# A change to a kernel

A Trainium2 kernel in Tile. Each change is traced through the code before it is run; then its result is given, and at the end why.

## The inputs

From the reference program:

~~~python
D_MODEL = 1024
BATCH = 1
SEQ = 1024
DEPTH = 2
CHUNK = 64
Q_BLOCK = 128
N_MIXERS = 2
N_A = (DEPTH + 1) // 2
N_B = DEPTH // 2
MLA_HEADS = 8
MLA_NOPE = 128
MLA_ROPE = 64
MLA_V = 128
MLA_Q_RANK = 384
MLA_KV_RANK = 256
MLA_IN = MLA_Q_RANK + MLA_KV_RANK + MLA_ROPE
ROPE_THETA = 10000.0
DIFF_HEADS = 8
DIFF_HEAD_DIM = 64
DIFF_V = 2 * DIFF_HEAD_DIM
DIFF_IN = 3 * DIFF_HEADS * 2 * DIFF_HEAD_DIM
D_FF = -(-8 * D_MODEL // (3 * 256)) * 256
ALPHA = (2 * DEPTH) ** 0.25
BETA = (8 * DEPTH) ** -0.25
LN_EPS = 1e-5
RMS_EPS = 1e-6
NEG_BIG = -1e30
kernel_name = "hybrid_mla_diffattn_deepnorm_encoder"
_drawn_inputs = setup_inputs
def setup_inputs(seed: int = 0) -> dict:
    key = jax.random.key(seed)
    ks = jax.random.split(key, 24)
    n = jax.random.normal
    f = jnp.float32
    d = D_MODEL
    return {
        "x": n(ks[0], (BATCH, SEQ, d), f),
        "mla_w_in": n(ks[1], (N_A, d, MLA_IN), f) * d ** -0.5,
        "mla_g_q": 1.0 + 0.02 * n(ks[2], (N_A, MLA_Q_RANK), f),
        "mla_g_kv": 1.0 + 0.02 * n(ks[3], (N_A, MLA_KV_RANK), f),
        "mla_w_uq": n(ks[4], (N_A, MLA_Q_RANK, MLA_HEADS * (MLA_NOPE + MLA_ROPE)), f) * MLA_Q_RANK ** -0.5,
        "mla_w_ukv": n(ks[5], (N_A, MLA_KV_RANK, MLA_HEADS * (MLA_NOPE + MLA_V)), f) * MLA_KV_RANK ** -0.5,
        "mla_w_o": n(ks[6], (N_A, MLA_HEADS * MLA_V, d), f) * (MLA_HEADS * MLA_V) ** -0.5 * BETA,
        "diff_w_in": n(ks[7], (N_B, d, DIFF_IN), f) * d ** -0.5,
        "diff_lam_q1": 0.1 * n(ks[8], (N_B, DIFF_HEAD_DIM), f),
        "diff_lam_k1": 0.1 * n(ks[9], (N_B, DIFF_HEAD_DIM), f),
        "diff_lam_q2": 0.1 * n(ks[10], (N_B, DIFF_HEAD_DIM), f),
        "diff_lam_k2": 0.1 * n(ks[11], (N_B, DIFF_HEAD_DIM), f),
        "diff_g_sub": 1.0 + 0.02 * n(ks[12], (N_B, DIFF_V), f),
        "diff_w_o": n(ks[13], (N_B, DIFF_HEADS * DIFF_V, d), f) * (DIFF_HEADS * DIFF_V) ** -0.5 * BETA,
        "ln_mix_g": 1.0 + 0.02 * n(ks[14], (DEPTH, d), f),
        "ln_mix_b": 0.02 * n(ks[15], (DEPTH, d), f),
        "ffn_w_gu": n(ks[16], (DEPTH, d, 2 * D_FF), f) * d ** -0.5,
        "ffn_w_down": n(ks[17], (DEPTH, D_FF, d), f) * D_FF ** -0.5 * BETA,
        "ln_ffn_g": 1.0 + 0.02 * n(ks[18], (DEPTH, d), f),
        "ln_ffn_b": 0.02 * n(ks[19], (DEPTH, d), f),
    }
def setup_inputs(seed=0):
    import zlib
    import numpy as np
    out = dict(_drawn_inputs(seed))
    spreads = {}
    factors = {'mla_g_q': 8.0, 'mla_g_kv': 8.0, 'diff_lam_k1': 8.0, 'diff_lam_q2': 8.0, 'diff_g_sub': 8.0}
    for name, (base, spread) in spreads.items():
        noise = np.random.default_rng([zlib.crc32(name.encode()), seed]).standard_normal(out[name].shape)
        drawn = base * np.exp(spread * noise) if base else spread * noise
        out[name] = __import__('jax').numpy.asarray(drawn.astype(out[name].dtype))
    for name, factor in factors.items():
        out[name] = (out[name] * factor).astype(out[name].dtype)
    return out
~~~

## The kernel

This version passes the check below. Parts that the changes do not touch are left out, as marked.

~~~python
import itertools
import math
from contextlib import ExitStack
import concourse.bass as bass
import concourse.tile as tile
from concourse import mybir
from concourse._compat import with_exitstack
F32 = mybir.dt.float32
F32R = mybir.dt.float32r
AF = mybir.ActivationFunctionType
ALU = mybir.AluOpType
PSUM = bass.MemoryType.PSUM
DRAM = bass.MemoryType.DRAM
P = 128
S = 1024
D = 1024
NTB = S // P
KD = D // P
H = 8
RQ = 384
RKV = 256
NQ = RQ // P
NKV = RKV // P
ROPE = 64
DFF = 2816
NFF = DFF // P
ALPHA = 4.0 ** 0.25
LN_EPS = 1e-5
RMS_EPS = 1e-6
MLA_SCALE = float(192.0 ** -0.5)
LAMBDA_INIT = 0.8 - 0.6 * math.exp(-0.3)
BIGF = 3.0e38
PS_BUFS = (4, 2, 2)
PS_BUFS_A = (2, 3, 3)
PS_BUFS_B = (3, 2, 2, 1)
LAST_ORDER = (6, 7, 4, 5, 2, 3, 0, 1)
@with_exitstack
def trunk(
    ctx: ExitStack,
    tc: tile.TileContext,
    x,
    xt_in,
    w_in_a,
    w_a1,
    w_a2,
    g_q,
    g_kv,
    w_o_a,
    w_b_qk,
    w_b_v,
    lam_q1,
    lam_k1,
    lam_q2,
    lam_k2,
    g_sub,
    w_o_b,
    ln_mix_g,
    ln_mix_b,
    w_gu,
    w_dn,
    ln_ffn_g,
    ln_ffn_b,
    c_ident,
    c_cos,
    c_sin,
    c_krope,
    c_bias_a,
    c_bias_b,
    out,
):
    nc = tc.nc
    V, A, G, T = nc.vector, nc.scalar, nc.gpsimd, nc.tensor
    cp = ctx.enter_context(tc.tile_pool(name="cp", bufs=1))
    sp = ctx.enter_context(tc.tile_pool(name="sp", bufs=8))
    ident = cp.tile([P, P], F32, tag="ident", name="ident")
    ones = cp.tile([P, P], F32, tag="ones", name="ones")
    cst = cp.tile([P, 48], F32, tag="cst", name="cst")
    edge = ctx.enter_context(tc.tile_pool(name="edge", bufs=1, side="right"))
    late = edge.tile([P, 504], F32, tag="edge", name="edge")
    wp = ctx.enter_context(tc.tile_pool(name="wp", bufs=3))
    big = ctx.enter_context(tc.tile_pool(name="big", bufs=5))
    ps, ps_bufs, ps_stack = None, None, None
    def banks(name, bufs):
        nonlocal ps, ps_bufs, ps_stack
        if ps_stack is not None:
            ps_stack.close()
        ps_stack, ps_bufs = ExitStack(), bufs
        ps = ps_stack.enter_context(tc.tile_pool(name=name, bufs=1, space=PSUM, reuse_waits="tile"))
    banks("ps0", PS_BUFS_A)
    dr = ctx.enter_context(tc.tile_pool(name="dr", bufs=1, space=DRAM))
    V.memset(ones, 1.0 / P)
    mhalf = cst[:, 0:2]
    V.memset(mhalf, -0.5)
    eps_rms = cst[:, 8:9]
    V.memset(eps_rms, RMS_EPS)
    def f32(t):
        return t.bitcast(F32)
    def big_tile(name, dt=F32R):
        return big.tile([P, 2, 1024], dt, tag="big", name=name)
    def ps_s(name):
        return ps.tile([P, 512], F32, tag="s", bufs=ps_bufs[0], name=name)
    def ps_m(name):
        return ps.tile([P, 512], F32, tag="m", bufs=ps_bufs[1], name=name)
    def ps_t(name):
        return ps.tile([P, 512], F32, tag="t", bufs=ps_bufs[2], name=name)
    def ps_o(name):
        return ps.tile([P, 512], F32, tag="o", bufs=ps_bufs[3], name=name) if len(ps_bufs) > 3 else ps_m(name)
    def spin(n, name):
        t = ps_s(name)
        for i in range(n):
            T.matmul(t[:, :P], ones, ones, start=True, stop=True)
    def small(name, n=1):
        return sp.tile([P, 2], F32, tag="small", name=name, bufs=22)[:, :n]
    newest = {}
    def load_w(src, cols, name, hi=None, lo=None, eng=None, raw=None, after=()):
        if raw is None:
            raw = wp.tile([P, 1024], F32, tag="wr", bufs=2, name=f"r_{name}")
        nc.sync.dma_start(raw[:, :cols], src)
        if hi is None:
            hi = wp.tile([P, 1024], F32R, tag="wh", name=f"h_{name}")
            lo = wp.tile([P, 1024], F32R, tag="wl", name=f"l_{name}")
        i = A.copy(hi[:, :cols], raw[:, :cols])
        j = (eng or G).tensor_tensor(lo[:, :cols], raw[:, :cols], f32(hi[:, :cols]), ALU.subtract)
        for k, key in zip((i, j), after):
            behind(k.ins, newest[key])
        return hi, lo
    def mm3(ps_out, pairs):
        n = len(pairs)
        for i, (lh, ll, rh, rl) in enumerate(pairs):
            T.matmul(ps_out, lh, rh, start=(i == 0), stop=False)
            T.matmul(ps_out, lh, rl, start=False, stop=False)
            T.matmul(ps_out, ll, rh, start=False, stop=(i == n - 1))
    def tr(ps_out, in_):
        T.transpose(ps_out, in_, ident)
    def bcast_row(pool, src, n, name, tag, eng=None):
        t = pool.tile([P, n], F32, tag=tag, name=name, bufs=1)
        (eng or nc.gpsimd).dma_start(t, src.partition_broadcast(P))
        return t
    def behind(i, j):
        tc.add_manual_dep(
            i, j.name,
            mybir.DependencyInfo(mybir.DependencyClass.NoSync, mybir.DependencyReason.DATA),
            reason="kept in program order",
        )
    def layer_norm(z, sums, junk, y, g, b, name, dst, n=1):
        nmu = small(f"nmu_{name}", 2)
        V.tensor_scalar(nmu[:, 0:1], sums[:, 0:1], sums[:, 1:2], -1.0 / (32 * D), ALU.add, ALU.mult)
# ... lines 148 to 166 left out
    def to_xT(y, xT, tb, name, where):
        hf, c = tb // 4, (tb % 4) * P
        for kq in range(0, KD, 4):
            pt = where[kq // 4](f"xTp_{name}_{kq}")
            for k in range(4):
                tr(pt[:, k * P:(k + 1) * P], y[:, (kq + k) * P:(kq + k + 1) * P])
            pv = pt.rearrange("p (k t) -> p k t", k=4)
            hi = xT[0][hf][:, kq:kq + 4, c:c + P]
            lo = xT[1][hf][:, kq:kq + 4, c:c + P]
            A.copy(hi, pv)
            V.tensor_tensor(lo, pv, f32(hi), ALU.subtract)
    def new_xT(pool, name):
        t = {
            (p, hf): pool.tile([P, KD, 512], F32R, tag=f"xT{p}{hf}", name=f"xT{p}{hf}_{name}")
            for hf in range(2) for p in range(2)
        }
        return [[t[p, hf] for hf in range(2)] for p in range(2)]
    def softmax_block(lp, q_pass, s_bias, i, scale, name):
# ... lines 185 to 187 left out
        l = lp.tile([P, 1024], F32, tag="l", name=f"l_{name}")
        mx = BIGF
        for b in range(nb):
            s = ps_s(f"s_{name}_{b}")
            ks = slice(b * w, (b + 1) * w)
            for j, (lh, rh) in enumerate(q_pass):
                T.matmul(s[:, :w], lh, rh[:, ks], start=(j == 0), stop=(j == len(q_pass) - 1))
            bv = s_bias[:, 896 - P * i + b * w:896 - P * i + (b + 1) * w]
# ... lines 196 to 203 left out
    def transpose_block(ptp, pts, l, i, name):
        qc = (i % 2) * P
        for jq in range(i // 4 + 1):
# ... lines 207 to 211 left out
            for jp in range(2 * jq, 2 * jq + (nj + 1) // 2):
                n = min(2, i + 1 - 2 * jp)
                if i % 2 == 0:
                    pts[jp] = tuple(
                        ptp.tile([P, 2, 256], F32R, tag=f"pt{c}", name=f"pt{c}_{name}_{jp}") for c in "hl"
                    )
                src = pt[:, (jp % 2) * 256:(jp % 2) * 256 + n * P].rearrange("p (j q) -> p j q", j=n)
                hv, lv = (t[:, :n, qc:qc + P] for t in pts[jp])
                newest["hi"] = A.copy(hv, src).ins
                newest["lo"] = V.tensor_tensor(lv, src, f32(hv), ALU.subtract).ins
    def pv_group(pts, g, v_of, name):
        po = ps_o(f"o_{name}")
        nj = 2 * g + 2
        for j in range(nj):
            hi, lo = pts[j // 2]
            vh, vl = v_of(j)
            c = slice(P, 256) if j == nj - 1 else slice(0, 256)
            first, last = j == 0, j == nj - 1
            for a, b, st, sp_ in ((vh, hi, first, False), (vh, lo, False, False), (vl, hi, False, last)):
                T.matmul(po[:, c], a, b[:, j % 2, c], start=st, stop=sp_, skip_group_check=True)
        return po
    def attention(score, turn, mix, fill, la, hp):
# ... lines 234 to 236 left out
        for b in range(la):
            score(*blocks[b])
        for b, (h, i) in enumerate(blocks):
            if b and i % 2 == 0:
                mix(blocks[b - 1][0], blocks[b - 1][1] // 2)
# ... lines 242 to 249 left out
    def out_proj(side, w_o, o_dram, x_src, x_dst, lng, lnb, xo):
        with tc.tile_pool(name="op0", bufs=2, side=side, reuse_waits="tile") as pool:
# ... lines 252 to 254 left out
            for h in range(H):
# ... lines 256 to 259 left out
                elif h == 6:
                    t = pool.tile([P, 2, D], F32R, tag=f"wo{h}", name=f"wo0_{h}", bufs=1)
# ... lines 262 to 264 left out
            for tb in LAST_ORDER:
                nm = f"a0_{tb}"
                of = pool.tile([P, H, P], F32, tag="of", name=f"of_{nm}", bufs=2)
                src = o_dram[tb // 2][:, :, (tb % 2) * P:(tb % 2) * P + P]
                nc.sync.dma_start(of, src.rearrange("h p q -> p h q"))
                ot = pool.tile([P, 2, D], F32R, tag="oh", name=f"oh_{nm}").rearrange("p a (h q) -> p a h q", h=H)
                oh, ol = ot[:, 0], ot[:, 1]
                for hs in (slice(0, 4), slice(4, 8)):
                    i = A.copy(oh[:, hs], of[:, hs])
                    j = V.tensor_tensor(ol[:, hs], of[:, hs], f32(oh[:, hs]), ALU.subtract)
                    if prev is None:
                        behind(i.ins, newest["hi"])
                        behind(j.ins, newest["lo"])
                zy = pool.tile([P, 2, D], F32, tag="zy", name=f"zy_{nm}")
                z, y = zy[:, 0], zy[:, 1]
                nc.sync.dma_start(z, x_src[tb * P:(tb + 1) * P, :])
                sums = small(f"sum_{nm}", 2)
                junk = []
                for nh in range(2):
                    c = slice(nh * 512, nh * 512 + 512)
                    m = (ps_m if nh == 0 else ps_t)(f"zp_{nm}_{nh}")
                    junk.append(m)
                    mm3(m, [(oh[:, h, :], ol[:, h, :], wo[h][0][:, c], wo[h][1][:, c]) for h in range(H)])
# ... lines 288 to 290 left out
                if tb == LAST_ORDER[-1]:
                    y = big_tile(f"y_{nm}", F32)[:, 0]
                layer_norm(z, sums, junk, y, g, b, nm, x_dst[tb * P:(tb + 1) * P, :])
                if prev is not None:
                    raw_x(prev[1], xo, prev[0], f"a0_{prev[0]}")
                prev = (tb, y)
        return lambda: raw_x(prev[1], xo, prev[0], f"a0_{prev[0]}")
    class OutProj:
        HEADS = H - 2
        def __init__(self, side, w_dr, o_dram, o_here, x_src, x_dst, scale):
            self.st = ExitStack()
            self.pool = self.st.enter_context(tc.tile_pool(name="op1", bufs=2, side=side, reuse_waits="tile"))
# ... lines 303 to 307 left out
            for h in range(H):
                if h < self.HEADS:
                    t = self.pool.tile([P, 2, D], F32R, tag=f"wo{h}", name=f"wo1_{h}", bufs=1)
                    nc.sync.dma_start(f32(t), w_dr[h])
                    self.wo.append((t[:, 0], t[:, 1]))
                else:
                    t = [wp.tile([P, D], F32R, tag=f"w{p}", name=f"w{p}o1_{h}") for p in "hl"]
# ... lines 315 to 317 left out
        def of(self, tb):
            nm, n = f"a1_{tb}", self.HEADS
            of = self.pool.tile([P, n, P], F32, tag="of", name=f"of_{nm}")
            src = self.o_dram[tb // 2][:n, :, (tb % 2) * P:(tb % 2) * P + P]
            nc.sync.dma_start(of, src.rearrange("h p q -> p h q"))
            first = tb in LAST_ORDER[:2]
            if tb == LAST_ORDER[0]:
                hl = [wp.tile([P, D], F32R, tag=f"w{p}", name=f"o{p}_{nm}") for p in "hl"]
            elif first:
                t = self.pool.tile([P, 2, D], F32R, tag="oh", name=f"oh_{nm}", bufs=1)
                hl = [t[:, p] for p in range(2)]
            else:
                t = big_tile(f"oh_{nm}")
                hl = [t[:, p] for p in range(2)]
            self.oh[tb] = [t.rearrange("p (h q) -> p h q", h=H) for t in hl]
            self.split(tb, slice(0, n), of)
            if first:
                z = wp.tile([P, D], F32, tag="wr", name=f"z_{nm}", bufs=2)
                self.z[tb] = (z, z)
            else:
                zy = big_tile(f"zy_{nm}", F32)
                self.z[tb] = (zy[:, 0], zy[:, 1])
            nc.sync.dma_start(self.z[tb][0], self.x_src[tb * P:(tb + 1) * P, :])
            self.sums[tb] = small(f"sum_{nm}", 2)
        def split(self, tb, hs, o):
            oh, ol = (t[:, hs] for t in self.oh[tb])
            A.activation(oh, o, AF.Copy, scale=self.scale)
            V.scalar_tensor_tensor(ol, o, self.scale, f32(oh), ALU.mult, ALU.subtract)
        def product(self, tb, nh, heads, stop):
# ... lines 347 to 352 left out
            for h in heads:
                for a, w in ((oh, 0), (oh, 1), (ol, 0)):
                    T.matmul(
                        m, a[:, h, :], self.wo[h][w][:, c], start=(start and h == heads[0] and a is oh and w == 0),
                        stop=(stop and h == heads[-1] and a is ol), skip_group_check=True,
                    )
        def added(self, tb, nh, scale, last):
            z, c = self.z[tb][0], slice(nh * 512, nh * 512 + 512)
            kw = {"accum_out": self.sums[tb][:, nh:nh + 1]} if last else {}
            V.scalar_tensor_tensor(z[:, c], z[:, c], scale, self.m[tb, nh], ALU.mult, ALU.add, **kw)
        def early(self, tb, heads):
            for nh in range(2):
                self.product(tb, nh, heads, heads[-1] == self.HEADS - 1)
            if heads[-1] == self.HEADS - 1:
                for nh in range(2):
                    self.added(tb, nh, ALPHA, False)
                    del self.m[tb, nh]
        def late(self, tb):
            self.split(tb, slice(self.HEADS, H), self.o_here(tb))
            first = tb in LAST_ORDER[:2]
            for nh in range(2):
                self.product(tb, nh, range(self.HEADS if first else 0, H), True)
                self.added(tb, nh, 1.0 if first else ALPHA, True)
        def rest(self, lng, lnb, xo):
            gb = big_tile("gb1", F32)
            for i, src in enumerate((lng, lnb)):
                nc.gpsimd.dma_start(gb[:, i], src.partition_broadcast(P))
            prev = None
            for tb in LAST_ORDER:
                if tb not in LAST_ORDER[:2]:
                    self.of(tb)
                if tb != LAST_ORDER[0]:
                    self.late(tb)
                z, y = self.z[tb]
                layer_norm(z, self.sums[tb], [self.m[tb, nh] for nh in range(2)], y, gb[:, 0], gb[:, 1],
# ... lines 388 to 393 left out
    def raw_x(y, xo, tb, name):
        c = slice((tb % 4) * P, (tb % 4) * P + P)
        for kh in range(2):
# ... lines 397 to 400 left out
            if tb >= 4:
                hi, lo = (t[:, :, c] for t in xo[kh, 0])
                A.copy(hi, pv)
                V.tensor_tensor(lo, pv, f32(hi), ALU.subtract)
                A.copy(xo["r", kh, 0][:, :, c], pv)
            elif kh == 0:
                V.tensor_tensor(xo["r", 0, 1][:, :, c], pv, xo["r", 0, 0][:, :, c], ALU.subtract)
            else:
                A.copy(xo["r", 1, 1][:, :, c], pv)
    def new_x(pools, name):
        xo = {}
        for kh in range(2):
            xo[kh, 0] = [
                pools[0].tile([P, 4, 512], F32R, tag=f"x{p}{kh}", name=f"x{p}{kh}_{name}", bufs=1) for p in "hl"
            ]
        for tag, pool, keys in (("ra", pools[1], ((1, 0), (1, 1))), ("rb", pools[2], ((0, 0), (0, 1)))):
            for kh, th in keys:
                xo["r", kh, th] = pool.tile([P, 4, 512], F32, tag=tag, name=f"xr{kh}{th}_{name}", bufs=2)
        return xo
    def split(dst, src, eng):
        hi, lo = dst
        A.copy(hi, src)
        eng.tensor_tensor(lo, src, f32(hi), ALU.subtract)
    turns = {"op": 0}
    def op_unit(src, eng, name, tags=("wh", "wl"), pool=None):
        tag = tags[turns["op"] % len(tags)]
        turns["op"] += 1
        where = wp if tag in ("wh", "wl") else pool
        t = where.tile([P, 2, 512], F32R, tag=tag, name=f"op_{name}", bufs=6 if pool is where else 3)
        split((t[:, 0], t[:, 1]), src, eng)
        return t
    def swap(side):
        return "left" if side == "right" else "right"
    def ffn(side, xo, xst, pending, layer, x_src, x_dst, lng, lnb, next_x):
        nm = f"f{layer}"
        h_dr = [dr.tile([7, P, 4, 512], F32, name=f"h_dr{layer}_{g}") for g in range(3)]
        xst[2].close()
        st = ExitStack()
        pool = st.enter_context(tc.tile_pool(name=f"ff{layer}", bufs=1, side=side, reuse_waits="tile"))
        pool4 = st.enter_context(tc.tile_pool(name=f"ft{layer}", bufs=1, side=swap(side), reuse_waits="tile"))
# ... lines 441 to 444 left out
        pg_dr = dr.tile([npre // 2, P, 4, 512], F32, name=f"pg_dr{layer}")
        def p1g0(n):
            t, i = (tmp[n], 2) if n in tmp and n > 1 else (pg[n // 2], 2 * (n % 2))
            return t[:, i], t[:, i + 1]
        def product(o, w, x, first):
            for k in range(4):
                kc = slice(k * P, (k + 1) * P)
                for a, b in ((0, 0), (0, 1), (1, 0)):
                    T.matmul(
                        o, w[:, a, kc], x[b][:, k, :], start=(first and k == 0 and (a, b) == (0, 0)),
                        stop=(k == 3 and a == 1), skip_group_check=True,
                    )
        def load(n):
            if n in r or n >= NFF:
                return
            r[n] = big_tile(f"gr{layer}_{n}", F32).rearrange("p a (b c) -> p (a b) c", b=2)
            nc.sync.dma_start(r[n], w_gu[layer, order[n]])
        def load_pre(n, eng):
            if n % 2 == 0:
                pg[n // 2] = big_tile(f"pg{layer}_{n}", F32).rearrange("p a (b c) -> p (a b) c", b=2)
            t = wp.tile([P, 2, 512], F32, tag="wr", name=f"gp{layer}_{n}", bufs=2)
            nc.sync.dma_start(t, w_gu[layer, order[n], :, :2])
            for i, pr in enumerate("12"):
                ops[n, pr] = op_unit(t[:, i], eng, f"gp{layer}_{n}_{pr}")
        begun = set()
        def prepare(n, pr):
# ... lines 471 to 483 left out
            if pr == "7":
                s3 = wp.tile([P, 2, 512], F32, tag="wr", name=f"s3_{layer}_{n}", bufs=2)[:, 0]
# ... lines 486 to 492 left out
        def consume(n, pr):
            w, nm_ = ops.pop((n, pr)), f"{layer}_{n}"
            if pr in "12":
                if pr == "1":
# ... lines 497 to 499 left out
                product(acc[n, "a"], w, xo["12".index(pr), 0], pr == "1")
                p1, g0 = p1g0(n)
                if pr == "1":
                    A.copy(p1, acc[n, "a"])
                else:
                    A.activation(g0, acc[n, "a"], AF.Silu)
                return
            if pr in "53":
# ... lines 508 to 519 left out
            u2, u3 = tmp[n][:, 0], tmp[n][:, 1]
            p1, g0 = p1g0(n)
            if pr == "6":
                V.tensor_tensor(u2, p1, acc[n, "b"], ALU.add)
# ... lines 524 to 535 left out
            if pr == ("4" if n < 2 else "3"):
                activations(n, u2, u3, p1, g0)
        def new_tmp(n):
            tmp[n] = pool_a.tile([P, 4, 512], F32, tag="ra", name=f"tmp{layer}_{n}", bufs=2)
            if 1 < n < npre:
                nc.sync.dma_start(tmp[n][:, 2:4], pg_dr[n // 2][:, 2 * (n % 2):2 * (n % 2) + 2])
        def activations(n, u2, u3, p1, g0):
            j, kh = n // 2, n % 2
            A.activation(u2, u2, AF.Silu)
            if kh == 0:
                hp[j] = big_tile(f"hp{layer}_{j}", F32).rearrange("p a (b c) -> p (a b) c", b=2)
            V.tensor_tensor(hp[j][:, kh], g0, p1, ALU.mult)
            V.tensor_tensor(hp[j][:, 3 - kh], u2, u3, ALU.mult)
            if kh:
# ... lines 550 to 558 left out
        def gates(n):
            for pr in "12":
                for i in (n, n + 1):
                    consume(i, pr)
            if n:
                nc.sync.dma_start(pg_dr[n // 2], pg[n // 2])
# ... lines 565 to 574 left out
        for key, where in (("t2", pool), ("t1", pool), ("b22", pool), ("t3", pool), ("t4", pool4)):
            xs[key] = [
                where.tile([P, 4, 512], F32R, tag=f"{key}{p}", name=f"{key}{p}_{nm}") for p in "hl"
            ]
        def part(key, k, src, eng):
            split([t[:, k] for t in xs[key]], src[:, k], eng)
        stream = [(n, pr) for n in range(2) for pr in "53"]
        for n in range(NFF):
            stream += [(n, pr) for pr in ("674" if n < 2 else "67543" if n < npre else "1627543")]
        ahead = 4
        def second(key, dst, a, b, eng):
            for k in range(4):
                V.tensor_tensor(dst[:, k], a[:, k], b[:, k], ALU.subtract)
                part(key, k, dst, eng)
# ... lines 589 to 604 left out
        for k in range(4):
            part("t4", k, r21, V)
        for i, u in enumerate(stream):
            if i + ahead < len(stream):
                prepare(*stream[i + ahead])
# ... lines 610 to 614 left out
        pool = st.enter_context(tc.tile_pool(name=f"fd{layer}", bufs=1, side=side, reuse_waits="tile"))
        stx = ExitStack()
        poolh = stx.enter_context(tc.tile_pool(name=f"fh{layer}", bufs=2, side=swap(side), reuse_waits="tile"))
        poolx = stx.enter_context(tc.tile_pool(name=f"fx{layer}", bufs=1, side=swap(side), reuse_waits="tile"))
# ... lines 619 to 622 left out
        tt = {
            j: poolx.tile([P, 2, 512], F32, tag=f"tt{j}", name=f"tt{layer}_{j}")
# ... lines 625 to 627 left out
        def load_down(dst, src):
            i = nc.sync.dma_start(dst, src).ins
            if in_order:
                behind(i, chain[-1])
            chain.append(i)
        def from_h(s, name, tags=tags):
            for gi, (j0, j1) in enumerate(groups):
                r = poolh.tile([P, 4, 512], F32, tag="rawh", name=f"rh{layer}_{name}_{gi}")
                load_down(r[:, :j1 - j0], h_dr[gi][s, :, :j1 - j0, :])
                for j in range(j0, j1):
                    yield op_unit(r[:, j - j0], V, f"h{layer}_{name}_{j}", tags, pool)
        def w_block(kh, cs, name):
            for gi, (j0, j1) in enumerate(groups):
                r = big_tile(f"rw{layer}_{name}_{gi}", F32).rearrange("p a (b c) -> p (a b) c", b=2)
                src = w_dn[layer, 11 * kh + j0:11 * kh + j1, :, cs].rearrange("f p c -> p f c")
                load_down(r[:, :j1 - j0], src)
                for j in range(j0, j1):
                    yield r[:, j - j0]
        def unit(src, name, eng=G, tags=tags):
            return op_unit(src, eng, f"w{layer}_{name}", tags, pool)
        def b11():
            for j in range(11):
                load_down(tt[j], w_dn[layer, j].rearrange("p (b c) -> p b c", b=2))
                yield unit(tt[j][:, 0], f"b11_{j}", V if j < early else G)
        def t1():
            for j in range(11):
                V.tensor_tensor(tt[j][:, 0], tt[j][:, 1], tt[j][:, 0], ALU.subtract)
                yield unit(tt[j][:, 0], f"t1_{j}")
        def t2():
            for j, r in enumerate(w_block(1, hi_half, "t2")):
                for i in range(2):
                    V.tensor_tensor(tt[j][:, i], r, tt[j][:, i], ALU.subtract)
                yield unit(tt[j][:, 0], f"t2_{j}")
        def t3():
            for j in range(11):
                yield unit(tt[j][:, 1], f"t3_{j}")
        def block(kh, cs, name):
            for j, r in enumerate(w_block(kh, cs, name)):
                yield unit(r, f"{name}_{j}")
        def t4():
            for j, r in enumerate(w_block(1, lo_half, "t4")):
                i = V.tensor_tensor(r, r, tt[j][:, 0], ALU.subtract).ins
                if j > 1:
                    behind(i, banks_read[-1])
                if next_x is not None:
                    yield unit(r, f"t4_{j}", G, ("o",))
                    continue
                t = poolx.tile([P, 2, 512], F32R, tag=f"tt{j}", name=f"wt4{layer}_{j}")
                split((t[:, 0], t[:, 1]), r, G)
                yield t
        def step(o, h, w, tb, first, last):
            c = slice(tb * P, (tb + 1) * P)
            for a, b_ in ((0, 0), (0, 1), (1, 0)):
                T.matmul(
                    o, h[:, a, c], w[:, b_], start=(first and (a, b_) == (0, 0)), stop=(last and a == 1),
                    skip_group_check=True,
                )
        def whole(o, hs, ws, first):
            for j, (h, w) in enumerate(zip(hs, ws)):
                for tb in range(4):
                    step(o[tb], h, w, tb, first and j == 0, j == 10)
        def rows(half, tb):
            return tb + 4 - 4 * half
        def added(half, cs, o, tb, acc=None, scale=1.0):
            n = rows(half, tb)
            banks_read.append(V.scalar_tensor_tensor(
                z[n][:, cs], z[n][:, cs], scale, o, ALU.mult, ALU.add,
                **({} if acc is None else {"accum_out": sums[n][:, acc:acc + 1]}),
            ).ins)
        def finish(tb, junk, y=None):
            y = z[tb] if y is None else y
            return layer_norm(z[tb], sums[tb], junk, y, g, b, f"{nm}_{tb}", x_dst[tb * P:(tb + 1) * P, :],
                              2 if next_x is None and tb == 3 else 1)
        def accumulators(name, tag):
            if tag == "x":
                return [ps_s(f"d{name}{layer}_{t}") for t in range(4)]
            return [(ps_m if t < 2 else ps_t)(f"d{name}{layer}_{t}") for t in range(4)]
        early = 3
        for tb in range(4):
            z[tb] = pool.tile([P, D], F32, tag="zd", name=f"z{layer}_{tb}", bufs=4)
# ... lines 708 to 710 left out
        x4, y4 = accumulators("x", "x"), accumulators("y", "y")
        whole(x4, hs, ws, True)
        for tb in range(4, 8):
            z[tb] = pool.tile([P, D], F32, tag="zu", name=f"z{layer}_{tb}", bufs=4)
        g = bcast_row(pool, lng, D, f"fg{layer}", "g")
        b = bcast_row(pool, lnb, D, f"fb{layer}", "b")
        in_order.append(True)
        hs = from_h(3, "5")
        hs = itertools.chain([next(hs)], hs)
# ... lines 720 to 722 left out
        for t in range(4):
            added(0, hi_half, x4[t], t, None, ALPHA)
            added(1, hi_half, x4[t], t, None, ALPHA)
            added(1, lo_half, x4[t], t, None, ALPHA)
        whole(y4, hs, t1(), True)
        for t in range(4):
            added(0, hi_half, y4[t], t)
# ... lines 730 to 733 left out
        y4 = accumulators("w", "y")
        whole(y4, from_h(4, "6"), t2(), True)
        for t in range(4):
            added(0, hi_half, y4[t], t)
        x4 = accumulators("v", "x")
        whole(x4, from_h(6, "3"), block(1, hi_half, "b22"), True)
        for t in range(4):
            added(0, hi_half, x4[t], t, 1)
# ... lines 742 to 745 left out
        def last(t):
            added(1, lo_half, y4[t], t, 0)
            finish(t, [y4[t], y4[t]])
# ... lines 749 to 763 left out
        else:
            gb = big_tile(f"gb_{nm}", F32)
            for i, src in enumerate((lng, lnb)):
                nc.gpsimd.dma_start(gb[:, i], src.partition_broadcast(P))
            whole(y4, from_h(2, "4", ("o",)), t4(), False)
            stx.close()
            new = next_x()
            with tc.high_priority(60):
                for t in range(4, 8):
                    to_xT(z[t], new, t, f"{nm}_{t}", (ps_s, ps_s))
            yb = [big_tile(f"y_{nm}_{i}", F32) for i in range(2)]
            junk = wp.tile([P, 2, 512], F32, tag="wr", name=f"junk_{nm}", bufs=2)
            for t in range(4):
# ... lines 777 to 779 left out
                )
                A.copy(y[:, hi_half], z[t][:, hi_half])
            for t in range(4):
                y = yb[t // 2][:, t % 2]
                normed.append(layer_norm(
                    y, sums[t], [junk[:, 0], junk[:, 1]], y, gb[:, 0], gb[:, 1], f"{nm}_{t}",
                    x_dst[t * P:(t + 1) * P, :],
                ))
                rest.append(lambda t=t, y=y: to_xT(y, new, t, f"{nm}_{t}", (ps_t, ps_s)))
        st.close()
        return new, rest, normed
    spin(8, "spin0")
    o_dr = [[dr.tile([H, P, 256], F32, name=f"o_dr{l}_{g}") for g in range(4)] for l in range(2)]
    zero_dr = dr.tile([P, 512], F32, name="zero_dr")
    wo_dr = [dr.tile([P, 2, D], F32, name=f"wo_dr{h}") for h in range(H)]
    xs_dr = [dr.tile([S, D], F32, name=f"xs_dr{l}") for l in range(3)]
    lat4 = [[big_tile(f"c{p}{hf}").rearrange("p a (b t) -> p (a b) t", b=2) for hf in range(2)] for p in range(2)]
    ast = ExitStack()
    krp = ast.enter_context(tc.tile_pool(name="krp", bufs=1))
    lat2 = [big_tile("ck_hi"), krp.tile([P, 2, S], F32R, tag="cklo", name="ck_lo")]
    kr1, kr2 = lat2[0][:, 1], lat2[1][:, 1]
    ba, cos, sin = (krp.tile([P, S], F32, tag=t, name=t) for t in ("ba", "cos", "sin"))
    def lat(p, k, t0, n):
        if k < 4:
            return lat4[p][t0 // 512][:, k, t0 % 512:t0 % 512 + n]
        return lat2[p][:, 0, t0:t0 + n]
    with tc.tile_pool(name="a0", bufs=2, side="right") as pool:
        xs, win = {}, []
        def load_x(tb, i=0, n=1):
            if tb not in xs:
                xs[tb] = (
                    pool.tile([P, D], F32R, tag="xh", name=f"xh{tb}", bufs=3),
                    pool.tile([P, D], F32R, tag="xl", name=f"xl{tb}", bufs=3),
                    pool.tile([P, D], F32, tag="x", name=f"x_{tb}", bufs=3),
                )
            xh, xl, xt = xs[tb]
            c = slice(i * D // n, (i + 1) * D // n)
            nc.sync.dma_start(xt[:, c], xt_in[tb, :, c])
            A.copy(xh[:, c], xt[:, c])
            V.tensor_tensor(xl[:, c], xt[:, c], f32(xh[:, c]), ALU.subtract)
        def load_w_in(k):
            hi = pool.tile([P, 704], F32R, tag=f"wih{k}", name=f"wih{k}", bufs=1)
            lo = pool.tile([P, 704], F32R, tag=f"wil{k}", name=f"wil{k}", bufs=1)
            raw = pool.tile([P, 704], F32, tag="wraw", name=f"wraw{k}", bufs=5)
            for c in (slice(0, 384), slice(384, 704)) if k == 0 else (slice(0, 704),):
                nc.sync.dma_start(raw[:, c], w_in_a[k][:, c])
                A.copy(hi[:, c], raw[:, c])
                (G if k > 2 and k % 2 else V).tensor_tensor(lo[:, c], raw[:, c], f32(hi[:, c]), ALU.subtract)
            win.append((hi, lo))
# ... lines 829 to 840 left out
        kt = pool.tile([P, NTB, P], F32, tag="kt", name="kt", bufs=1)
# ... lines 842 to 855 left out
        def latents(tb, hq, hk):
            junk = pool.tile([P, 384], F32, tag="junk", name=f"junk{tb}")
# ... lines 858 to 865 left out
            cn = pool.tile([P, 768], F32, tag="cn", name=f"cn{tb}")
            ra = pool.tile([P, 64], F32, tag="ra", name=f"ra{tb}")
            rb = pool.tile([P, 64], F32, tag="rb", name=f"rb{tb}")
# ... lines 869 to 876 left out
        def turn_c(tb, cn):
            hf, c, tcs = tb // 4, slice((tb % 4) * P, (tb % 4) * P + P), slice(tb * P, tb * P + P)
            for k0, nk, dst in ((0, 4, [t[hf][:, :, c] for t in lat4]), (4, 2, [t[:, :, tcs] for t in lat2])):
                pc = ps_s(f"cp{tb}_{k0}")
                for k in range(nk):
                    tr(pc[:, k * P:(k + 1) * P], cn[:, (k0 + k) * P:(k0 + k + 1) * P])
                src = pc[:, :nk * P].rearrange("p (k t) -> p k t", k=nk)
                A.copy(dst[0], src)
                V.tensor_tensor(dst[1], src, f32(dst[0]), ALU.subtract)
        done = []
# ... lines 887 to 900 left out
    nlam = cst[:, 24:25]
    lv = [late[:, 64 * i:64 * i + 64] for i in range(4)]
    dots = late[:, 256:258]
    def load_late():
        nc.sync.dma_start(gs, g_sub)
        for t, src in zip(lv, (lam_q1, lam_k1, lam_q2, lam_k2)):
            nc.sync.dma_start(t, src.partition_broadcast(P))
    def make_late():
        V.tensor_scalar(gs, gs, 1.0 - LAMBDA_INIT, None, ALU.mult)
        for i in range(2):
            V.tensor_tensor(lv[2 * i], lv[2 * i], lv[2 * i + 1], ALU.mult)
            V.tensor_reduce(dots[:, i:i + 1], lv[2 * i], mybir.AxisListType.X, ALU.add)
        A.activation(dots, dots, AF.Exp)
        V.tensor_tensor(nlam, dots[:, 1:2], dots[:, 0:1], ALU.subtract)
        V.tensor_scalar(nlam, nlam, -LAMBDA_INIT, None, ALU.add)
    with ast as st:
        pool = st.enter_context(tc.tile_pool(name="a1", bufs=2, reuse_waits="tile"))
        vp = st.enter_context(tc.tile_pool(name="a1v", bufs=12, side="right", reuse_waits="tile"))
        lp = st.enter_context(tc.tile_pool(name="a1l", bufs=4, side="right", reuse_waits="tile"))
        ptp = st.enter_context(tc.tile_pool(name="a1p", bufs=5, side="right", reuse_waits="tile"))
        vt, qr, qn, kn, wts, lt, pts = {}, {}, {}, {}, {}, {}, {}
        def q_rope(pr, hf):
# ... lines 923 to 930 left out
            ra = pool.tile([P, 512], F32, tag="qra", name=f"qra{pr}_{hf}", bufs=1)
            rb = pool.tile([P, 512], F32, tag="qrb", name=f"qrb{pr}_{hf}", bufs=1)
# ... lines 933 to 936 left out
            q0 = pool.tile([P, 512], F32R, tag="qr0", name=f"qr0_{pr}_{hf}", bufs=3)
            q1 = pool.tile([P, 512], F32R, tag="qr1", name=f"qr1_{pr}_{hf}", bufs=3)
            A.copy(q0[0:64, :], ra[0:64, :])
            V.tensor_tensor(q0[64:128, :], ra[0:64, :], f32(q0[0:64, :]), ALU.subtract)
            A.copy(q1[64:128, :], ra[64:128, :])
            V.tensor_tensor(q1[0:64, :], ra[64:128, :], f32(q1[64:128, :]), ALU.subtract)
            qr[2 * pr, hf] = q0
            qr[2 * pr + 1, hf] = q1
        def values(pr, tb):
# ... lines 946 to 952 left out
            vh = vp.tile([P, 256], F32R, tag="vh", name=f"vh{pr}_{tb}")
            vl = vp.tile([P, 256], F32R, tag="vl", name=f"vl{pr}_{tb}")
            A.copy(vh, m[:, :256])
            V.tensor_tensor(vl, m[:, :256], f32(vh), ALU.subtract)
            vt[pr, tb] = (vh, vl)
        def q_nope(h, hf):
# ... lines 959 to 965 left out
            qh = pool.tile([P, 512], F32R, tag="qh", name=f"qh{h}_{hf}", bufs=3)
            ql = pool.tile([P, 512], F32R, tag="ql", name=f"ql{h}_{hf}", bufs=3)
            A.copy(qh, m)
            V.tensor_tensor(ql, m, f32(qh), ALU.subtract)
            qn[h, hf] = (qh, ql)
        def k_nope(h, hf):
            wh, wl = wts["h", h]
            if hf == 0:
                kn[h] = tuple(pool.tile([P, S], F32R, tag=f"kn{p}", name=f"kn{p}_{h}") for p in range(2))
            kh, kl = kn[h]
            t0 = hf * 512
            hs = slice(t0, t0 + 512)
            m = ps_m(f"kn{h}_{hf}")
            mm3(m, [(wh[:, (3 + k) * P:(4 + k) * P], wl[:, (3 + k) * P:(4 + k) * P],
                     lat(0, NQ + k, t0, 512), lat(1, NQ + k, t0, 512)) for k in range(NKV)])
            A.copy(kh[:, hs], m)
            V.tensor_tensor(kl[:, hs], m, f32(kh[:, hs]), ALU.subtract)
        def split_wo(h):
            for p, t in enumerate(load_w(w_o_b[h], 1024, f"pwo{h}")):
                nc.sync.dma_start(wo_dr[h][:, p], f32(t))
        def score_a(h, i):
            hf, c = i // 4, slice((i % 4) * P, (i % 4) * P + P)
            (qh, ql), (kh, kl), qq = qn[h, hf], kn[h], qr[h, hf]
            l, r = softmax_block(
                lp,
                [(qh[:, c], kh), (qh[:, c], kl), (ql[:, c], kh), (qq[:, c], kr1), (qq[:, c], kr2)],
                ba, i, MLA_SCALE, f"a{h}_{i}",
            )
            n = (i + 1) * P
            newest["scale"] = G.tensor_scalar(l[:, :n], l[:, :n], r, 1.0, ALU.mult, ALU.mult).ins
            lt[h, i] = l
        def turn_a(h, i):
            transpose_block(ptp, pts.setdefault((h, i // 2), {}), lt.pop((h, i)), i, f"a{h}_{i}")
        def mix_a(h, g):
            hc = slice((h % 2) * P, (h % 2) * P + P)
            po = pv_group(pts.pop((h, g)), g, lambda j: tuple(v[:, hc] for v in vt[h // 2, j]), f"a{h}_{g}")
            ob = vp.tile([P, 256], F32, tag="ob", name=f"ob{h}_{g}", bufs=2)
            A.copy(ob, po[:, :256])
            nc.sync.dma_start(o_dr[0][g][h], ob)
        fill = {}
        def at(slot, fn, *args):
            fill.setdefault(slot, []).append(lambda: fn(*args))
        for fn, args in ((q_rope, (0, 0)), (q_nope, (0, 0)), (k_nope, (0, 0))):
            at(-1, fn, *args)
        for slot, tbs in ((0, (0, 1)), (2, (2, 3)), (3, (4, 5)), (4, (6, 7))):
# ... lines 1011 to 1030 left out
        def store_zeros():
            t = wp.tile([P, 1024], F32R, tag="wl", name="zeros")
            A.copy(t[:, :512], ba[:, :512])
            nc.sync.dma_start(zero_dr, f32(t[:, :512]))
        at(14, store_zeros)
        attention(score_a, turn_a, mix_a, fill, 2, (0, 0))
    banks("ps2", PS_BUFS)
    def x_pools(name, side):
        stacks = [ExitStack() for _ in range(3)]
        pools = [
            x.enter_context(tc.tile_pool(name=f"{n}{name}", bufs=1, side=side, reuse_waits="tile"))
            for x, n in zip(stacks, ("xo", "xa", "xb"))
        ]
        return new_x(pools, name), stacks + [pools[1]]
    xst, wts = ExitStack(), {}
    def next_x():
        pool = xst.enter_context(tc.tile_pool(name="xp0", bufs=1, side="right", reuse_waits="tile"))
        wts["v", 0] = [load_w(w_b_v[0, kh], 1024, f"wbv0_{kh}") for kh in range(2)]
        return new_xT(pool, "f0")
# ... lines 1050 to 1053 left out
    with ExitStack() as st:
        lp = st.enter_context(tc.tile_pool(name="b1l", bufs=5, reuse_waits="tile"))
        pool = st.enter_context(tc.tile_pool(name="b1", bufs=2, reuse_waits="tile"))
        ptp = st.enter_context(tc.tile_pool(name="b1p", bufs=4, reuse_waits="tile"))
        bb = pool.tile([P, S], F32, tag="bb", name="bb", bufs=1)
        nc.sync.dma_start(bb, c_bias_b)
        vt, lt, pts, sqs, q_slot = {}, {}, {}, {}, {}
        qt = [big_tile(f"bq{j}") for j in range(2)]
        kt = [big_tile(f"bk{j}") for j in range(2)]
        ob = big_tile("bo", F32)
        q_hi = [qt[0][:, 0], qt[0][:, 1], qt[1][:, 0]]
        q_lo = [qt[1][:, 1]] + [pool.tile([P, S], F32R, tag=f"ql{j}", name=f"ql{j}", bufs=1) for j in range(2)]
# ... lines 1066 to 1069 left out
        def values_b(pr, tb):
# ... lines 1071 to 1081 left out
            vh = pool.tile([P, 256], F32R, tag="vh", name=f"bvh{pr}_{tb}", bufs=10)
            vl = pool.tile([P, 256], F32R, tag="vl", name=f"bvl{pr}_{tb}", bufs=10)
            i = A.copy(vh, m[:, :256])
            j = V.tensor_tensor(vl, m[:, :256], f32(vh), ALU.subtract)
            vt[pr, tb] = (vh, vl)
            return i.ins, j.ins
        def proj_b(h, which, hf):
            if (which, h) not in wts:
                wts[which, h] = load_w(w_b_qk[h, which], 1024, f"wb{h}_{which}")
            wh, wl = wts[which, h]
            hs = slice(hf * 512, hf * 512 + 512)
            m = ps_m(f"bp{h}_{which}_{hf}")
            mm3(m, [(wh[:, k * P:k * P + P], wl[:, k * P:k * P + P], xT[0][hf][:, k, :], xT[1][hf][:, k, :])
                    for k in range(KD)])
            sc = float(2.0 ** (h + 1) / 8.0)
            if which == 0:
                j = 2 * h + (hf if h < H - 1 else 1 - hf)
                q2, ql = q_slot[h, hf] = q_hi[j % 3], q_lo[j % 3]
                for mp in range(2):
                    a = slice(mp * 64, mp * 64 + 64)
                    b = slice(64 - mp * 64, 128 - mp * 64)
                    qh = q2[:, mp * 512:mp * 512 + 512]
                    A.activation(qh[a], m[a, :], AF.Copy, scale=sc)
                    V.scalar_tensor_tensor(
                        ql[a, mp * 512:mp * 512 + 512], m[a, :], sc, f32(qh[a]), ALU.mult, ALU.subtract
                    )
                    nc.gpsimd.dma_start(qh[b], qh[a])
            else:
                for mp in range(2):
                    a = slice(mp * 64, mp * 64 + 64)
                    b = slice(64 - mp * 64, 128 - mp * 64)
                    k = kt[h % 2][:, mp]
                    A.copy(k[a, hs], m[a, :])
                    V.tensor_tensor(k[b, hs], m[a, :], f32(k[a, hs]), ALU.subtract)
        def score_b(h, i):
            c = slice((i % 4) * P, (i % 4) * P + P)
            n = (i + 1) * P
            (q2, ql), k = q_slot[h, i // 4], kt[h % 2]
            (l0, r0), (l1, r1) = [
                softmax_block(
                    lp,
                    [(t[:, m * 512:m * 512 + 512][:, c], k[:, m]) for t in (q2, ql)],
                    bb, i, float(2.0 ** -(h + 1)), f"b{h}_{i}_{m}",
                )
                for m in range(2)
            ]
            G.tensor_scalar(l1[:, :n], l1[:, :n], r1, nlam, ALU.mult, ALU.mult)
            V.scalar_tensor_tensor(l0[:, :n], l0[:, :n], r0, l1[:, :n], ALU.mult, ALU.add)
            lt[h, i] = l0
        def turn_b(h, i):
            transpose_block(ptp, pts.setdefault((h, i // 2), {}), lt.pop((h, i)), i, f"b{h}_{i}")
        def mix_b(h, g):
            hc = slice((h % 2) * P, (h % 2) * P + P)
            po = pv_group(pts.pop((h, g)), g, lambda j: tuple(v[:, hc] for v in vt[h // 2, j]), f"b{h}_{g}")
            V.tensor_copy(o_rows(h, g), po[:, :256])
        def o_rows(h, g, n=1):
            return ob[:, h % 2, g * 256:(g + n) * 256]
        def last_rows(tb):
            return ob[:, :, tb * P:(tb + 1) * P]
        def norm_b(h, g0=0, g1=4):
            t = lp.tile([P, S], F32, tag="l", name=f"sq{h}_{g0}")
            sqs[h, g0] = [(t[:, (g - g0) * 256:min(g + 2, g1) * 256 - g0 * 256],
                           o_rows(h, g, min(2, g1 - g))) for g in range(g0, g1, 2)]
            for sq, o in sqs[h, g0]:
                A.activation(sq, o, AF.Square)
        def norm_b2(h, g0=0, g1=4):
            parts = []
            for i, (sq, o) in enumerate(sqs.pop((h, g0))):
                m = ps_s(f"ms{h}_{g0}_{i}")[:, :sq.shape[1]]
                T.matmul(m, ones, sq, start=True, stop=True)
                parts.append((sq, o, m))
            for r, _, m in parts:
                A.activation(r, m, AF.Ln, bias=eps_rms, scale=1.0)
            for r, o, _ in parts:
                A.activation(r, r, AF.Exp, scale=-0.5)
                G.tensor_tensor(o, o, r, ALU.mult)
            if h < H - 2:
                for g in range(g0, g1):
                    nc.sync.dma_start(o_dr[1][g][h], o_rows(h, g))
        fill = {}
        def at(slot, fn, *args):
            fill.setdefault(slot, []).append(lambda: fn(*args))
        def table():
            tc.keep_in_program_order(A.add_instruction(mybir.InstLoadActFuncSet(
                name=nc.get_next_instruction_name(), act_func_set_id=6, engine=mybir.EngineType.Activation)))
        def first_values():
            for tb in range(4, 8):
                out_of_banks = values_b(0, tb)
                if tb < 7:
                    for i, j in zip(normed[tb - 3], out_of_banks):
                        behind(i, j)
        at(-1, first_values)
        at(-1, rest[0])
        at(-1, proj_b, 0, 0, 1)
        for tb in range(4):
            for fn in rest[tb + 1:tb + 2]:
                at(-1, fn)
            at(-1, values_b, 0, tb)
        at(-1, proj_b, 0, 0, 0)
        at(-1, proj_b, 0, 1, 0)
        at(-1, proj_b, 0, 1, 1)
        at(-1, table)
        for h in range(1, H):
            b = 8 * (h - 1)
            for j, slot in enumerate((2, 3, 5, 6) if h < H - 1 else (1, 2, 3, 5)):
                at(b + slot, proj_b, h, j // 2, j % 2 if h < H - 1 else 1 - j % 2)
            if h % 2 == 0:
                for slot, tb in ((1, 0), (3, 1), (6, 2), (7, 3), (8, 4), (9, 5), (10, 6), (13, 7)):
                    at(b + slot, values_b, h // 2, tb)
        for h in range(H - 1):
            at(8 * h + 9, norm_b, h)
            at(8 * h + 10, norm_b2, h)
        at(8 * H - 6, norm_b, H - 1, 3, 4)
        at(8 * H - 5, norm_b2, H - 1, 3, 4)
        at(8 * H - 4, norm_b, H - 1, 2, 3)
        at(8 * H - 3, norm_b2, H - 1, 2, 3)
        first, second = LAST_ORDER[:2]
        proj = []
        def begin_out():
            xst.close()
            proj.append(OutProj("right", wo_dr, o_dr[1], last_rows, xs_dr[1], xs_dr[2], gs))
        b = 8 * (H - 1) - 2
        at(b, begin_out)
        for slot, what, args in (
            (2, "early", (first, (0, 1))), (3, "early", (first, (2, 3))), (4, "early", (first, (4, 5))),
            (6, "early", (second, (0, 1, 2))), (7, "early", (second, (3, 4, 5))),
            (9, "late", (first,)),
        ):
            at(b + slot, lambda what, *a: getattr(proj[0], what)(*a), what, *args)
# ... lines 1211 to 1218 left out
def kernel(**inputs):
# ... lines 1220 to 1224 left out
    def cc(v):
        return np.ascontiguousarray(v)
# ... lines 1227 to 1288 left out
    for name, v in arrays.items():
        v = cc(v)
        dram[f"in_{name}"] = v
        args.append(nc.dram_tensor(f"in_{name}", v.shape, mybir.dt.from_np(v.dtype), kind="ExternalInput").ap())
    args.append(nc.dram_tensor("out_0_dram", (S, D), F32, kind="ExternalOutput").ap())
    with tile.TileContext(nc, schedule_with_timeline_sim=True) as tc:
        trunk(tc, *args)
    r = run_bass_kernel_spmd(nc, [dram], core_ids=[0])
    return r.results[0]["out_0_dram"].reshape(1, S, D)
~~~

## The check

Each version is built for the chip and then run in the instruction-level simulator with its race detector on. The run must end, and the outputs must be finite and agree with the reference within bounds. A version can fail by a data race, a semaphore race, a deadlock, NaN or inf, wrong values, a read of memory that it has not written, or a refusal by the build. The simulator fills memory that was never written with NaN and refuses most reads of bytes that still belong to an earlier tile. Tile gives a tile its slot at its first write; tiles of one tag take their slots in the order in which the code first writes them, while other ready work may be reordered; a deadlock over slots is found when the kernel is built. The race detector takes semaphore waits and drains, with what follows from them, as order. Queue order serves between TensorE's matmuls and transposes, except in the row-tile case below; on another engine it does not order a compute instruction's write after an earlier compute instruction's read, whatever the distance. It also counts as data races, when nothing orders them, two engines on one PSUM bank and 32-partition quadrant, reads included; two matmuls from different row tiles of one tiling mode into one bank and quadrant; and two Pool instructions in which different Q7 cores both read or both write the same 16 partitions, the cores being counted from each operand's start partition. A wait on an engine's compute instruction covers its earlier compute instructions. Most reads of SBUF or PSUM bytes last written under another tensor's name are refused, padding included.

## Change 1, to the kernel above

~~~diff
--- before.py
+++ after.py
@@ -76,7 +76,8 @@
     ones = cp.tile([P, P], F32, tag="ones", name="ones")
     cst = cp.tile([P, 48], F32, tag="cst", name="cst")
     edge = ctx.enter_context(tc.tile_pool(name="edge", bufs=1, side="right"))
-    late = edge.tile([P, 504], F32, tag="edge", name="edge")
+    late = edge.tile([P, 376], F32, tag="edge", name="edge")
+    ones_r = edge.tile([P, P], F32R, tag="ones_r", name="ones_r")
     wp = ctx.enter_context(tc.tile_pool(name="wp", bufs=3))
     big = ctx.enter_context(tc.tile_pool(name="big", bufs=5))
     ps, ps_bufs, ps_stack = None, None, None
@@ -89,6 +90,7 @@
     banks("ps0", PS_BUFS_A)
     dr = ctx.enter_context(tc.tile_pool(name="dr", bufs=1, space=DRAM))
     V.memset(ones, 1.0 / P)
+    A.copy(ones_r, ones)
     mhalf = cst[:, 0:2]
     V.memset(mhalf, -0.5)
     eps_rms = cst[:, 8:9]
@@ -1142,13 +1144,18 @@
             t = lp.tile([P, S], F32, tag="l", name=f"sq{h}_{g0}")
             sqs[h, g0] = [(t[:, (g - g0) * 256:min(g + 2, g1) * 256 - g0 * 256],
                            o_rows(h, g, min(2, g1 - g))) for g in range(g0, g1, 2)]
-            for sq, o in sqs[h, g0]:
+            for i, (sq, o) in enumerate(sqs[h, g0]):
                 A.activation(sq, o, AF.Square)
+                u = wp.tile([P, 2, 512], F32R, tag="wr", name=f"sp{h}_{g0}_{i}", bufs=2)
+                u = [u[:, j, :sq.shape[1]] for j in range(2)]
+                split(u, sq, V)
+                sqs[h, g0][i] = (sq, o, u)
         def norm_b2(h, g0=0, g1=4):
             parts = []
-            for i, (sq, o) in enumerate(sqs.pop((h, g0))):
+            for i, (sq, o, u) in enumerate(sqs.pop((h, g0))):
                 m = ps_s(f"ms{h}_{g0}_{i}")[:, :sq.shape[1]]
-                T.matmul(m, ones, sq, start=True, stop=True)
+                for j in range(2):
+                    T.matmul(m, ones_r, u[j], start=(j == 0), stop=(j == 1))
                 parts.append((sq, o, m))
             for r, _, m in parts:
                 A.activation(r, m, AF.Ln, bias=eps_rms, scale=1.0)
~~~

### Trace

1. Diff, hunk by hunk.
 - Hunk 1: `late` shrinks from 504 to 376 columns. The `edge` pool (right side, bufs=1) gains the tag `ones_r`, [P, 128] F32R.
 - Hunk 2: `A.copy(ones_r, ones)` follows the memset of `ones`.
 - Hunk 3, norm_b: each square gets a tile `u`, [P,2,512] F32R, in `wp` under tag "wr" with bufs=2. It is filled by `split(u, sq, V)` and carried in `sqs` as a third element.
 - Hunk 3, norm_b2: one fp32 matmul into a `ps_s` bank becomes two F32R matmuls that accumulate.

2. The `edge` pool. Before, it took 504*4 = 2016 bytes per partition. Now it takes 376*4 = 1504 plus 128*4 = 512, again 2016. Both parts are multiples of 32 bytes, so the space does not grow. The printed slices of `late` are `lv`, which ends at 256, and `dots`, columns 256:258. Both lie below 376. The definition of `gs` is in lines left out, so nothing is claimed about it.

3. `ones_r`. `V.memset(ones, 1.0 / P)` writes `ones` and the ScalarE copy reads it, a dependency that Tile tracks. 1/128 is a power of two and survives F32R rounding exactly. ScalarE writes all 128 columns before any norm_b2 reads them. Closed by `A.copy(ones_r, ones)`.

4. Shapes and values. For a full head, g takes 0 and 2, each `sq` is 512 wide and `u[:, j, :512]` fits the tile. For `norm_b(7, 3, 4)` there is one pair of width min(5,4)*256 - 768 = 256, and `u[:, j, :256]` is fully written by `split`. The list is enumerated while `sqs[h, g0][i]` is replaced at the current index, which is safe in Python. The unpacking in norm_b2 takes three elements and the entries have three.

5. The matmul pair. Both operands are F32R in SBUF. The output is at most 512 fp32 columns, one bank. j=0 has start and j=1 has stop, on the same columns, so the second adds to the first, as the Trainium skill's PSUM page describes for `first_mm`. hi + lo restores the square closely, so values are not the concern.

6. Does `u` in "wr" block the weight loads? Take h=0: norm_b is at slot 9, norm_b2 at slot 10. Slot 10 also holds `proj_b(2, 0, 0)`, added to the list first, whose `load_w` takes a "wr" tile. The order in the tag is u0, u1, then the raw tile. The raw DMA waits for the matmuls on u0, which stand later in the code. Those matmuls need u0, `ones_r` and a `ps_s` bank. proj_b uses `ps_m`, and no `ps_s` tile stands between the raw tile and norm_b2. Head 2's scores come only some slots later. The norm_b2 matmuls are therefore ready work that may be scheduled past the blocked load. There is delay here but no cycle. A middle head, h=3 (slots 33 and 34), has the same picture, with the value loads' raw tiles ahead of `u` where present. Those are freed by their own split, which needs nothing of norm_b.

7. Who else holds "wr" near the end? `begin_out` runs at slot b = 8*7 - 2 = 54 and builds `OutProj`. In `of`, for `first = tb in LAST_ORDER[:2]`, that is tb 6 and 7, the line is `z = wp.tile([P, D], F32, tag="wr", name=f"z_{nm}", bufs=2)`. It is followed by the DMA from `x_src`, its first write. There are two such tiles and the tag has two slots.

8. How long do they live? `self.z[tb] = (z, z)`; `early` adds into z, `late` adds again, and `rest` gives it to `layer_norm` with y = z. So z6 is not released before `rest` normalises tb 6, and z7 not before tb 7. Both need `late(tb)`. That calls `self.split(tb, slice(self.HEADS, H), self.o_here(tb))` on `ob[:, :, tb*P:...]`, heads 6 and 7, and multiplies by their weights.

9. When is `u` of head 6 asked for? norm_b(6) is at slot 8*6 + 9 = 57 and norm_b2(6) at slot 58. Head 7's raw loads fall at slots 50 and 51-53, ahead of `begin_out`. The order in the tag, as far as the printed calls show, is then: head 7's raws with u(5)0 and u(5)1 between them, z6 and z7 (if both are made in `begin_out`), u(6)0, u(6)1, u(7,3), u(7,2).

10. Is `of` called for both in the constructor? Lines 303-307 and 315-317 of `__init__` and 347-352 of `product` are left out. The printed code narrows it. `rest` calls `of` only for tb outside LAST_ORDER[:2]. The slot list has only "early" and "late". `early(first, (0, 1))` at slot 56 already needs `oh[6]`, so z6 is in place before slot 57. `early(second, (0, 1, 2))` at slot 60 needs `oh[7]`. No printed `at` entry loads it separately, and the constructor is the natural place. It is not proved by a printed line.

11. Follow that case. After slot 54, z6 and z7 occupy both "wr" slots. `A.copy` into u(6)0 waits for one to be released. The release of z6 needs layer_norm(6), which needs late(6). That reads `ob` rows of head 6, columns 768:896, after `G.tensor_tensor(o, o, r, ALU.mult)` in norm_b2(6). That r comes from the matmul on u(6)1, which follows u(6)0 in the tag. z7 has the same chain. The cycle is: u(6) waits for z, z waits for late, late waits for norm_b2(6), norm_b2(6) waits for u(6). Reordering cannot open it, because every link is a data dependency or a slot.

12. The alternative, in which z7 is first written only at slot 60 after u(7,2). z6 holds one slot and u(6)0 and u(6)1 pass through the other. u(6)1 waits for the matmul on u(6)0, which is ready work. u(7,3) and u(7,2) follow, then z7. For these tiles that arrangement drains. It would need `of(7)` hidden in `product`, which the printed structure makes unlikely.

13. Remaining places. `sq` stays live in its "l" slot as before and norm_b2 overwrites it as r. The A.copy and the V subtract read `sq` before `A.activation(r, m, AF.Ln, ...)` writes it, under tracked dependencies. GpSimd touches no PSUM in the new lines. No race is seen.

14. Weighing. Operands, space, shapes and arithmetic hold. The fault is slot ownership: the last heads' `u` tiles queue behind two z tiles that live until `rest` and need those same norms. It holds on every schedule once both z tiles precede slot 57, and the build finds slot cycles. The forecast is a deadlock, with the unseen constructor lines as the residual doubt.

Verdict before the run: it deadlocks (chance of passing: 8 in 100).

### Result

The version deadlocked.

~~~text
DeadlockException: Deadlock detected!
Tile of_a1_2_16023 (needed by I-16024, InstDMACopy from kernel.py::324) is waiting for a slot of tag 'of' of pool 'op1' (bufs=2); all of that tag's slots are held by of_a1_4_15841, of_a1_5_15932.
Tile sp6_0_0_15401 (needed by I-15402, InstTensorCopy from kernel.py::424) is waiting for a slot of tag 'wr' of pool 'wp' (bufs=2); all of that tag's slots are held by z_a1_6_15171, z_a1_7_15179.
Tile oh_a1_4_15843 (needed by I-15844, InstActivation from kernel.py::346) is waiting for a slot of tag 'big' of pool 'big' (bufs=5); all of that tag's slots are held by bk1_10192, bo_10193, bq0_10189, bq1_10190, gb1_15778.
If the tiles on a line above must be live at the same time, raise bufs= for their tag or give some of them another tag.
  line 1301, in kernel: with tile.TileContext(nc, schedule_with_timeline_sim=True) as tc:
~~~

## Trying a fix

Step 11 found it: sp6_0_0 waits for tag 'wr' (bufs=2), held by z_a1_6 and z_a1_7. The message confirms both z tiles precede it. The split squares need storage outside `wp`; each half-head's high and low parts fit one "l" tile.

~~~diff
--- before.py
+++ after.py
@@ -1142,13 +1142,11 @@
             return ob[:, :, tb * P:(tb + 1) * P]
         def norm_b(h, g0=0, g1=4):
-            t = lp.tile([P, S], F32, tag="l", name=f"sq{h}_{g0}")
-            sqs[h, g0] = [(t[:, (g - g0) * 256:min(g + 2, g1) * 256 - g0 * 256],
-                           o_rows(h, g, min(2, g1 - g))) for g in range(g0, g1, 2)]
-            for i, (sq, o) in enumerate(sqs[h, g0]):
-                A.activation(sq, o, AF.Square)
-                u = wp.tile([P, 2, 512], F32R, tag="wr", name=f"sp{h}_{g0}_{i}", bufs=2)
-                u = [u[:, j, :sq.shape[1]] for j in range(2)]
-                split(u, sq, V)
-                sqs[h, g0][i] = (sq, o, u)
+            t = lp.tile([P, S], F32R, tag="l", name=f"sq{h}_{g0}")
+            w = (g1 - g0) * 256
+            u = [t[:, 512:512 + w], t[:, :w]]
+            sq, o = f32(u[1]), o_rows(h, g0, g1 - g0)
+            A.activation(sq, o, AF.Square)
+            split(u, sq, V)
+            sqs[h, g0] = [(sq, o, u)]
         def norm_b2(h, g0=0, g1=4):
             parts = []
@@ -1197,6 +1195,8 @@
                     at(b + slot, values_b, h // 2, tb)
         for h in range(H - 1):
-            at(8 * h + 9, norm_b, h)
-            at(8 * h + 10, norm_b2, h)
+            at(8 * h + 7, norm_b, h, 0, 2)
+            at(8 * h + 8, norm_b2, h, 0, 2)
+            at(8 * h + 9, norm_b, h, 2, 4)
+            at(8 * h + 10, norm_b2, h, 2, 4)
         at(8 * H - 6, norm_b, H - 1, 3, 4)
         at(8 * H - 5, norm_b2, H - 1, 3, 4)
~~~

The squares no longer wait for `wr`, so the z tiles cannot block them. Each half uses one 4096-byte "l" tile, with the low part in place, and only one such tile crosses a slot, as before; no space is added. Groups 0 and 1 are likely mixed by slot 8h+4. The left-out calls for head 7 likely cover at most two groups. Those two points and the in-place F32R view are the remaining risks. Chance of passing: 84 in 100.

The patched version was refused by the build.

~~~text
DOES NOT COMPILE: [INTERNAL_ERROR] [NCC_INLA001] Unhandled exception with message: === BIR verification failed ===
Reason: Instruction output is consumed by FP32r matmult I-11224 but is not rounded to FP32r
Instruction: I-11166
Opcode: Activation
Instruction Source: (Activation: I-11166)Source Kernel "kernel:"File "kernel.py",line 1148
Output index: 0
Argument AP:
Access Pattern: [[1024,128],[1,512]]
Offset: 0
Memory Location: {sq0_0_11165}@SB<0,104448>(128x4096)#Internal DebugInfo: <sq0_0_11165||[128, 1024]>
[cut]
~~~

### A second try, on top of the first

The first fault is gone: the version passes the slot stage. The first patch fell short in the operand rule that the new, cut message names. I-11166 is the Square that writes fp32 into sq0_0, offset 0, 512 columns. `split` then writes the rounded low part over these same columns, and matmul I-11224 reads the same tile as F32R. The later rounded write does not excuse the unrounded one. Ln and Exp, which reuse `sq` as `r`, would write there unrounded too. A repair has to give the F32R operands a tile that only `split` writes. The square takes its own short-lived "l" tile, dead once split. The reciprocal root moves into the `ps_s` bank `m`, so VectorE must multiply, since GpSimd cannot read PSUM. Thus one "l" tile still crosses a slot.

~~~diff
--- before.py
+++ after.py
@@ -1142,9 +1142,10 @@
             return ob[:, :, tb * P:(tb + 1) * P]
         def norm_b(h, g0=0, g1=4):
-            t = lp.tile([P, S], F32R, tag="l", name=f"sq{h}_{g0}")
             w = (g1 - g0) * 256
-            u = [t[:, 512:512 + w], t[:, :w]]
-            sq, o = f32(u[1]), o_rows(h, g0, g1 - g0)
+            sq = lp.tile([P, S], F32, tag="l", name=f"sq{h}_{g0}")[:, :w]
+            o = o_rows(h, g0, g1 - g0)
             A.activation(sq, o, AF.Square)
+            t = lp.tile([P, S], F32R, tag="l", name=f"sp{h}_{g0}")
+            u = [t[:, :w], t[:, 512:512 + w]]
             split(u, sq, V)
             sqs[h, g0] = [(sq, o, u)]
@@ -1155,10 +1156,10 @@
                 for j in range(2):
                     T.matmul(m, ones_r, u[j], start=(j == 0), stop=(j == 1))
-                parts.append((sq, o, m))
+                parts.append((m, o, m))
             for r, _, m in parts:
                 A.activation(r, m, AF.Ln, bias=eps_rms, scale=1.0)
             for r, o, _ in parts:
                 A.activation(r, r, AF.Exp, scale=-0.5)
-                G.tensor_tensor(o, o, r, ALU.mult)
+                V.tensor_tensor(o, o, r, ALU.mult)
             if h < H - 2:
                 for g in range(g0, g1):
~~~

The F32R tile is now written only by the rounding copy and subtract, so the refused pattern is absent. Ln and Exp run in place in one fp32 bank and VectorE takes a single PSUM input. The "l" tag carries one more tile per half, but it needs only `ob` and is released by the split, so no cycle is expected among five slots. Values and left-out calls for head 7 remain the smaller doubts. Chance of passing: 85 in 100.

The patched version passed the check.

The run confirms that the build accepts the patch and that all checks pass; the patched version was not run on a chip. The patch cures both faults and keeps the change, giving up norming a full head at once and GpSimd's multiply. "a tile that only `split` writes" is stronger than shown: the message asks only that an output consumed by an FP32r matmul be rounded. "The split squares need storage outside `wp`" is also too strong: the deadlock message offers more slots or another tag, which could be in `wp` if the space allows. Head 7's widths and the time of the mixes were guesses at left-out lines.

## Why change 1 failed

One rule decides change 1, and a second decided the first patch. The check's text gives the first: tiles of one tag are first written in code order, so a new tile cannot overtake the earlier ones, and it waits while live tiles hold all the tag's slots. Before the change, the squares asked only for an "l" tile, which the residuals never use, and the fp32 matmul read it directly.

The second rule comes from the build's refusal of the first patch: an output that an FP32r matmul consumes has to be rounded to FP32r. That fault came with the first patch. In the change as handed in, `u` was a tile of its own that `split` alone wrote.

On a chip. The build stops while the instructions are being ordered, so no program exists and nothing reaches a chip.

The trace in hindsight. The forecast was right: steps 7, 8 and 11 decided it. Step 9 is false in "Head 7's raw loads fall at slots 50 and 51-53": with b=48 and slots (1, 2, 3, 5), `proj_b` runs at 49, 50, 51 and 53, and `load_w` is reached at 49 and 51. Both still precede slot 54, so the order stands. Step 10 left open when z7 is made; the message lists it among the holders, which rules out the alternative in step 12. Step 6's claim that the earlier heads drain agrees with the message, where the first square tile of head 6 is the one waiting in 'wr' and no earlier head's tile holds a slot. The patched version takes the squares out of 'wr', so it does not test that claim.

To carry over. When a change puts new tiles into an existing small tag, list that tag's other users wherever they stand in the code, and see whether tiles that live until after work that needs the new tile can fill all its slots. Here two residual tiles filled a two-slot tag before the last norms asked for it. When a repair packs such tiles together, keep a compute instruction's unrounded output out of the whole tile that an F32R matmul reads, even where a rounded write comes in between.
